# A change to a kernel

A Trainium2 kernel in Tile for eight cores. Each change is traced through the code before it is run; then its result is given, and at the end why.

## The inputs

From the reference program:

~~~python
D_MODEL = 1024
BATCH = 1
SEQ = 512
DEPTH = 1
PLE_DIM = 256
D_MIX = D_MODEL
CONV_WIDTH = D_MIX // 2
CONV_HEADS = 8
POOL_WIDTH = D_MIX - CONV_WIDTH
POOL_WINDOWS = (2, 4, 8, 16)
POOL_GROUP = POOL_WIDTH // len(POOL_WINDOWS)
IN_PROJ_WIDTH = 3 * CONV_WIDTH + POOL_WIDTH
CONV_K = 3
PEER_HEADS = 8
PEER_QDIM = 256
PEER_HALF = PEER_QDIM // 2
N_KEYS = 128
N_EXPERTS = N_KEYS * N_KEYS
PEER_TOPK = 16
TOKEN_BLOCK = 128
EPS = 1e-6
kernel_name = "hybrid_conv_pool_peer_block"
_drawn_inputs = setup_float32
def setup_float32(seed: int = 0) -> dict:
    key = jax.random.key(0)
    ks = jax.random.split(key, 20)
    f32 = jnp.float32
    def nrm(k, shape, scale):
        return jax.random.normal(k, shape, f32) * scale
    def gain(k, shape):
        return 1.0 + 0.05 * jax.random.normal(k, shape, f32)
    return {
        "x": nrm(ks[0], (BATCH, SEQ, D_MODEL), 1.0),
        "p": nrm(ks[1], (DEPTH, BATCH, SEQ, PLE_DIM), 1.0),
        "g_mix": gain(ks[2], (DEPTH, D_MODEL)),
        "w_in": nrm(ks[3], (DEPTH, D_MODEL, IN_PROJ_WIDTH), D_MODEL ** -0.5),
        "conv_w": nrm(ks[4], (DEPTH, CONV_K, CONV_WIDTH), CONV_K ** -0.5),
        "pool_w": nrm(ks[5], (DEPTH, len(POOL_WINDOWS), POOL_GROUP, POOL_GROUP), POOL_GROUP ** -0.5),
        "pool_scale": gain(ks[6], (DEPTH, POOL_WIDTH)),
        "w_o": nrm(ks[7], (DEPTH, D_MIX, D_MODEL), D_MIX ** -0.5),
        "g_ffn": gain(ks[8], (DEPTH, D_MODEL)),
        "w_q": nrm(ks[9], (DEPTH, D_MODEL, PEER_HEADS * PEER_QDIM), D_MODEL ** -0.5),
        "sub_keys": nrm(ks[10], (DEPTH, PEER_HEADS, 2, N_KEYS, PEER_HALF), PEER_HALF ** -0.5),
        "expert_u": nrm(ks[11], (DEPTH, N_EXPERTS, D_MODEL), D_MODEL ** -0.5),
        "expert_v": nrm(ks[12], (DEPTH, N_EXPERTS, D_MODEL), PEER_HEADS ** -0.5),
        "g_ple": gain(ks[13], (DEPTH, D_MODEL)),
        "w_ple_gate": nrm(ks[14], (DEPTH, D_MODEL, D_MODEL), D_MODEL ** -0.5),
        "w_ple_proj": nrm(ks[15], (DEPTH, PLE_DIM, D_MODEL), PLE_DIM ** -0.5),
        "g_final": gain(ks[16], (D_MODEL,)),
    }
def setup_float32(seed=0):
    import zlib
    import numpy as np
    out = dict(_drawn_inputs(seed))
    spreads = {}
    factors = {'g_ple': 7.703}
    for name, (base, spread) in spreads.items():
        noise = np.random.default_rng([zlib.crc32(name.encode()), seed]).standard_normal(out[name].shape)
        drawn = base * np.exp(spread * noise) if base else spread * noise
        out[name] = __import__('jax').numpy.asarray(drawn.astype(out[name].dtype))
    for name, factor in factors.items():
        out[name] = (out[name] * factor).astype(out[name].dtype)
    return out
def setup_inputs():
    return {k: jnp.asarray(v).astype(jnp.bfloat16) for k, v in setup_float32(0).items()}
~~~

## The kernel

This version passes the check below.

~~~python
import numpy as np
import ml_dtypes
import concourse.bass as bass
import concourse.tile as tile
from concourse import mybir
ALU = mybir.AluOpType
ACTF = mybir.ActivationFunctionType
BF = mybir.dt.bfloat16
F32 = mybir.dt.float32
I32 = mybir.dt.int32
G8 = [list(range(8))]
EPS = 1e-6
SEGS = ((0, 1, 16), (1, 1, 8), (2, 2, 5), (4, 4, 3), (8, 8, 1))
NU1 = 7
NXB = 16
NC_ = sum(na * nb for _, na, nb in SEGS)
def input_shard_spec():
    ax = ("core_a", "core_b", "hbm")
    return {
        "p": (None, None, ax, None),
        "conv_w": (None, None, ax),
        "w_q": (None, None, ax),
        "sub_keys": (None, ax, None, None, None),
    }
def _band():
    t = np.arange(512)
    out = np.zeros((8, 128, 5, 128), np.float32)
    for g in range(4):
        hw = 1 << g
        lo = np.clip(t - hw, 0, 512)
        hi = np.clip(t + hw, 0, 512)
        m = ((t[:, None] >= lo[None]) & (t[:, None] < hi[None])) / (hi - lo)[None] - np.eye(512)
        blk = lambda i, j: m[128 * i:128 * i + 128, 128 * j:128 * j + 128]
        tab = np.stack([blk(0, 0), blk(1, 1), blk(3, 3), blk(0, 1), blk(2, 1)], 1)
        out[2 * g:2 * g + 2] = tab[None]
    return out.astype(ml_dtypes.bfloat16).reshape(8, 128, 640)
def kernel(tc, ins, outs):
    nc = tc.nc
    out = outs[0]
    pid = nc.sync.partition_id()
    band_d = nc.inline_tensor(_band(), name="band_tab")
    ident_d = nc.inline_tensor(np.eye(128).astype(ml_dtypes.bfloat16), name="ident_tab")
    pair = (np.arange(128)[:, None] % 64 == np.arange(128)[None] % 64).astype(np.float32)
    pair_d = nc.inline_tensor(pair, name="pair_tab")
    quar = (np.arange(128)[:, None] % 32 == np.arange(128)[None] % 32).astype(np.float32)
    quar_d = nc.inline_tensor(quar, name="quar_tab")
    selT = np.zeros((128, 4, 64), np.float32)
    for c in range(4):
        for r in range(8):
            for q in range(16):
                selT[r * 16 + q, c, 16 * c + q] = 1
    sel_d = nc.inline_tensor(selT.astype(ml_dtypes.bfloat16).reshape(128, 256), name="sel_tab")
    from contextlib import ExitStack
    es = ExitStack()
    with es:
        per = es.enter_context(tc.sbuf_pool(name="per", bufs=1))
        psT = es.enter_context(tc.psum_pool(name="psT", bufs=1))
        psU = es.enter_context(tc.psum_pool(name="psU", bufs=1))
        xu = [psU.tile([128, 512], F32, name=f"xu{b}") for b in range(2)]
        psM = es.enter_context(tc.psum_pool(name="psM", bufs=2))
        psB = es.enter_context(tc.psum_pool(name="psB", bufs=3))
        def mm(shape=(128, 512)):
            return psM.tile(list(shape), F32, name="mm", tag="mm")
        def big(shape=(128, 512), dt=F32):
            return psB.tile(list(shape), dt, name="big", tag="big")
        def tr(shape):
            return psT.tile(list(shape), BF, name="tr", tag="tr")
        dma = nc.sync.dma_start
        ust = es.enter_context(tc.sbuf_pool(name="ust", bufs=7))
        early = tc.sbuf_pool(name="early", bufs=1)
        ea = early.__enter__()
        DEP = mybir.DependencyInfo(mybir.DependencyClass.Sync, mybir.DependencyReason.DATA)
        paced = []
        gate_dma = [None]
        def pdma(lag=4, eng=None, **kw):
            d = (eng or nc.sync).dma_start(**kw)
            if gate_dma[0] is not None:
                after(d, gate_dma[0])
            if len(paced) >= lag:
                tc.add_manual_dep(d.ins, paced[-lag].ins.name, DEP, reason="pacing")
            paced.append(d)
            return d
        def fill(n, prev=None):
            w = big()
            for _ in range(n):
                m = nc.tensor.matmul(w[:], lhsT=warm[:, 0:128], rhs=warm[:], start=True, stop=True)
                if prev is not None:
                    after(m, prev)
            return m
        def after(a, b):
            tc.add_manual_dep(a.ins, b.ins.name, DEP, reason="order")
        ident = per.tile([128, 128], BF, name="ident")
        dma(out=ident[:], in_=ident_d[:, :])
        eps_s = per.tile([128, 2], F32, name="eps_s")
        nc.vector.memset(eps_s[:, 0:1], EPS)
        nc.vector.memset(eps_s[:, 1:2], 4 * EPS)
        rs0 = per.tile([128, 1], F32, name="rs0")
        nc.scalar.activation(out=rs0[:], in_=eps_s[:, 0:1], func=ACTF.Sqrt)
        warm = per.tile([128, 512], BF, name="warm")
        nc.vector.memset(warm[:], 0.0)
        rows = ea.tile([16, 128], BF, name="rows")
        nc.vector.memset(rows[:], 0.0)
        dma(out=rows[0:8, :], in_=ins["g_mix"][0].rearrange("(k d) -> k d", d=128))
        dma(out=rows[8:12, :], in_=ins["pool_scale"][0].rearrange("(k d) -> k d", d=128))
        dma(out=rows[12:15, 0:64], in_=ins["conv_w"][0])
        x_sb = ea.tile([128, 4, 1024], BF, name="x_sb", tag="x8")
        xv = ins["x"][0].rearrange("(b p) d -> p b d", p=128)
        w_in = ea.tile([128, 8, 4, 64], BF, name="w_in")
        wiv = ins["w_in"][0].rearrange("(k d) (s c) -> d k s c", d=128, s=4)
        for j in range(4):
            (nc.scalar.dma_start if j % 2 == 0 else dma)(out=x_sb[:, j, :], in_=xv[:, j, :])
        for j, s in ((0, 1), (1, 0), (3, 3), (2, 2)):
            dma(out=w_in[:, :, j, :], in_=wiv[:, :, s, bass.ds(pid * 64, 64)])
        band = ea.tile([128, 5, 128], BF, name="band")
        pdma(out=band[:].rearrange("p a b -> p (a b)"), in_=band_d[bass.ds(pid, 1), :, :].rearrange("o p f -> (o p) f"))
        pwh = ea.tile([128, 8, 128], BF, name="pwh")
        pdma(out=pwh[64:128, :, :], in_=ins["pool_w"][0].rearrange("g (r c) d -> c (g r) d", c=64))
        x_own = ea.tile([128, 512], BF, name="x_own")
        for hf in range(2):
            pdma(out=x_own[64 * hf:64 * hf + 64, :], in_=ins["x"][0][bass.ds(pid * 64, 64), 512 * hf:512 * hf + 512])
        woc = ea.tile([128, 4, 1024], BF, name="woc")
        wocv = ins["w_o"][0][0:512].rearrange("(r g p) n -> g r p n", r=8, p=16)
        for g in range(4):
            pdma(out=woc[:, g, :], in_=wocv[g])
        wop = ea.tile([128, 4, 1024], BF, name="wop")
        wov = ins["w_o"][0][512:1024].rearrange("(g d) n -> d g n", d=128)
        for g in range(0, 4, 2):
            pdma(out=wop[:, g:g + 2, :], in_=wov[:, g:g + 2, :])
        pair_s = ea.tile([128, 128], F32, name="pair_s")
        rowb = lambda nm, src, lag=4: [pdma(lag=lag, out=nm[64 * hf:64 * hf + 64, :], in_=src[512 * hf:512 * hf + 512].unsqueeze(0).to_broadcast([64, 512])) for hf in range(2)]
        gf = ea.tile([128, 512], BF, name="gf")
        UT = per.tile([128, 16, 4, 128], F32, name="UT", tag="UT")
        uv = ins["expert_u"][0].rearrange("(c i j) d -> c j i d", c=8, j=128)
        us = []
        def load_u(i0, i1):
            for i in range(i0, i1):
                u = ust.tile([128, 1024], BF, name="u", tag="u")
                pdma(lag=99 if i < 7 else 3, out=u[:], in_=uv[bass.ds(pid, 1), :, i, :].rearrange("o p f -> (o p) f"))
                us.append(u)
        load_u(0, 1)
        iok_s = per.tile([128, 128], I32, name="iok_s")
        nc.gpsimd.iota(iok_s[:], pattern=[[1, 128]], base=0, channel_multiplier=0)
        iox_s = per.tile([128, 128, 16], BF, name="iox_s")
        nc.gpsimd.iota(iox_s[:], pattern=[[1, 128], [0, 16]], base=0, channel_multiplier=0, allow_small_or_imprecise_dtypes=True)
        identf = per.tile([128, 128], F32, name="identf")
        nc.gpsimd.tensor_copy(identf[:], ident[:])
        one_s = per.tile([128, 1], F32, name="one_s")
        nc.gpsimd.memset(one_s[:], 1.0)
        ones_f = ea.tile([128, 128], F32, name="ones_f")
        nc.gpsimd.memset(ones_f[:], 1.0)
        def rpow(dst, ssq, n, e=0):
            root = per.tile([128, n], F32, name="root", tag=f"root{n}")
            nc.scalar.activation(out=root[:], in_=ssq, func=ACTF.Sqrt, bias=eps_s[:, e:e + 1])
            nc.vector.reciprocal(dst, root[:])
        fill(7)
        cols_ps = tr((128, 16))
        nc.tensor.transpose(cols_ps[:], rows[:], ident[0:16, 0:16])
        cols = per.tile([128, 16], F32, name="cols")
        nc.vector.tensor_copy(cols[:], cols_ps[:])
        xT = ea.tile([128, 8, 512], BF, name="xT")
        ssq = per.tile([128, 4], F32, name="ssq")
        rstd = per.tile([128, 4], F32, name="rstd")
        row_ps = mm()
        for b in range(4):
            t = big((128, 8, 128), BF)
            for k in range(8):
                xm = nc.tensor.transpose(t[:, k, :], x_sb[:, b, 128 * k:128 * k + 128], ident[:])
            if b < 3:
                fill(3, xm)
            xTb = xT[:, :, 128 * b:128 * b + 128]
            nc.vector.tensor_copy(xTb[:, 0:4, :], t[:, 0:4, :])
            nc.vector.tensor_copy(xTb[:, 4:8, :], t[:, 4:8, :])
            sq = ea.tile([128, 1024], BF, name="sq", tag="sq")
            nc.scalar.activation(out=sq[:], in_=x_sb[:, b, :], func=ACTF.Square, scale=1.0 / 32, accum_out=ssq[:, b:b + 1])
        for b in (0, 1, 3, 2):
            wv = w_in[:, :, b, :]
            (nc.gpsimd if b % 2 else nc.vector).tensor_tensor(out=wv, in0=wv, in1=cols[:, 0:8].unsqueeze(2).to_broadcast([128, 8, 64]), op=ALU.mult)
        rpow(rstd[:], ssq[:], 4)
        cb_ps = mm()
        for k in range(8):
            cbm = nc.tensor.matmul(cb_ps[:], lhsT=w_in[:, k, 0:2, :].rearrange("p s c -> p (s c)"), rhs=xT[:, k, :], start=(k == 0), stop=(k == 7))
        fr = [cbm]
        def fchain(m):
            after(m, fr[0])
            fr[0] = m
        v_ps = big((128, 512))
        def v_mm(ks):
            for k in ks:
                fchain(nc.tensor.matmul(v_ps[:], lhsT=w_in[:, k, 2:4, :].rearrange("p s c -> p (s c)"), rhs=xT[:, k, :], start=(k == 0), stop=(k == 7)))
        v_mm(range(0, 4))
        for b in range(4):
            dgb = ea.tile([128, 128], F32, name="dgb", tag="dgb", bufs=4)
            nc.vector.tensor_scalar(out=dgb[:], in0=ones_f[:], scalar1=rstd[:, b:b + 1], scalar2=None, op0=ALU.mult)
            fchain(nc.tensor.transpose(row_ps[:, 128 * b:128 * b + 128], dgb[:], identf[:]))
        row = ea.tile([128, 512], F32, name="row")
        row2 = ea.tile([64, 512], F32, name="row2")
        nc.scalar.activation(out=row2[:], in_=row_ps[0:64, :], func=ACTF.Square)
        nc.scalar.activation(out=row[:], in_=row_ps[:], func=ACTF.Copy)
        v_mm(range(4, 8))
        uT = ea.tile([128, 512], BF, name="uT")
        nc.scalar.activation(out=uT[64:128, :], in_=v_ps[64:128, :], func=ACTF.Copy)
        c_sb = ea.tile([64, 512], F32, name="c_sb")
        nc.vector.tensor_tensor(out=c_sb[:], in0=row2[:], in1=cb_ps[0:64, :], op=ALU.mult)
        z = ea.tile([64, 514], BF, name="z")
        nc.gpsimd.memset(z[:, 0:1], 0.0)
        nc.gpsimd.memset(z[:, 513:514], 0.0)
        zm = nc.vector.tensor_tensor(out=z[:, 1:513], in0=c_sb[:], in1=v_ps[0:64, :], op=ALU.mult)
        fchain(fill(2))
        u_ps = tr((128, 4, 64))
        for b in range(4):
            fchain(nc.tensor.transpose(u_ps[:, b, :], uT[64:128, 128 * b:128 * b + 128], ident[64:128, 64:128]))
        u_sb = ea.tile([128, 4, 64], BF, name="u_sb")
        usm = nc.vector.tensor_tensor(out=u_sb[:], in0=u_ps[:], in1=rstd[:].unsqueeze(2).to_broadcast([128, 4, 64]), op=ALU.mult)
        after(usm, zm)
        b_sb = ea.tile([64, 512], F32, name="b_sb")
        after(nc.vector.tensor_tensor(out=b_sb[:], in0=row[64:128, :], in1=cb_ps[64:128, :], op=ALU.mult), usm)
        dg = ea.tile([64, 3, 64], BF, name="dg")
        for k in range(3):
            nc.gpsimd.tensor_scalar(out=dg[:, k, :], in0=ident[0:64, 0:64], scalar1=cols[0:64, 12 + k:13 + k], scalar2=None, op0=ALU.mult)
        pb0 = ea.tile([128, 4], F32, name="pb0")
        nc.gpsimd.partition_broadcast(pb0[:], identf[0:1, 0:4])
        yc_ps = mm()
        for k in range(3):
            fchain(nc.tensor.matmul(yc_ps[0:64, :], lhsT=dg[:, k, :], rhs=z[:, k:k + 512], start=(k == 0), stop=(k == 2)))
        yp_ps = big((128, 512))
        for b in range(4):
            steps = [(b, 0 if b == 0 else 2 if b == 3 else 1)]
            if b > 0:
                steps.append((b - 1, 3))
            if b < 3:
                steps.append((b + 1, 4))
            for n, (src, tb) in enumerate(steps):
                ym = nc.tensor.matmul(yp_ps[64:128, 128 * b:128 * b + 128], lhsT=u_sb[:, src, :], rhs=band[:, tb, :],
                                      start=(n == 0), stop=(n == len(steps) - 1))
                fchain(ym)
        yT = ea.tile([128, 512], BF, name="yT")
        nc.scalar.activation(out=yT[64:128, :], in_=yp_ps[64:128, :], func=ACTF.Copy)
        nc.vector.tensor_tensor(out=yT[0:64, :], in0=b_sb[:], in1=yc_ps[0:64, :], op=ALU.mult)
        gate_dma[0] = fill(1, ym)
        load_u(1, 3)
        rowb(gf, ins["g_ffn"][0], 99)
        pdma(lag=99, out=pair_s[:], in_=pair_d[:, :])
        load_u(3, 7)
        wq = ea.tile([128, 4, 2, 256], BF, name="wq")
        wqv = ins["w_q"][0].rearrange("(q p e) n -> p q e n", q=4, e=2)
        for q in range(4):
            pdma(lag=99, out=wq[:, q, :, :], in_=wqv[:, q, :, :])
        sk = per.tile([128, 2, 128], BF, name="sk")
        h_ps = mm()
        xom = nc.tensor.matmul(h_ps[:], lhsT=ident[:], rhs=x_own[:], start=True, stop=False, skip_group_check=True)
        after(xom, gate_dma[0])
        fr[0] = xom
        fchain(fill(3, xom))
        yTo = ea.tile([128, 8, 64], BF, name="yTo")
        yTc = ea.tile([128, 4, 64], BF, name="yTc")
        with tc.collective(replica_groups=G8, shared_outs=[yTo[64:128], yTc[:]], sems=2) as cc:
            inc = cc.remote_dma_broadcast_einops(yTc[:], yT[0:64, :], remote_sem=cc.sems[1], rearrange="R (g p) (S t) -> S (R p) g t", sizes={"p": 16})
            inc2 = cc.remote_dma_broadcast_einops(yTo[64:128], yT[64:128, :], remote_sem=cc.sems[0], rearrange="R p (S t) -> S p R t")
            cc.wait_inc(cc.sems[1], inc, acquire=[yTc[:]])
            cc.wait_inc(cc.sems[0], inc2, acquire=[yTo[64:128]])
        py_ps = big((128, 4, 64))
        def conv_mm(rs):
            for r in rs:
                for hf in range(2):
                    fchain(nc.tensor.matmul(h_ps[64 * hf:64 * hf + 64, :], lhsT=yTc[:, r, :], rhs=woc[:, r, 512 * hf:512 * hf + 512],
                                            start=False, stop=False, skip_group_check=True))
        conv_mm((0, 1))
        for g in range(4):
            for rr in range(2):
                fchain(nc.tensor.matmul(py_ps[:, g, :], lhsT=pwh[64:128, 2 * g + rr, :], rhs=yTo[64:128, 2 * g + rr, :], start=(rr == 0), stop=(rr == 1)))
        conv_mm((2, 3))
        yP = ea.tile([128, 4, 64], BF, name="yP")
        nc.vector.tensor_tensor(out=yP[:], in0=py_ps[:], in1=cols[:, 8:12].unsqueeze(2).to_broadcast([128, 4, 64]), op=ALU.mult)
        for g in range(4):
            for hf in range(2):
                hm = nc.tensor.matmul(h_ps[64 * hf:64 * hf + 64, :], lhsT=yP[:, g, :], rhs=wop[:, g, 512 * hf:512 * hf + 512],
                                 start=False, stop=(g == 3), skip_group_check=True)
        def row_rstd(src, nm, mat=pair_s, tie=lambda m: None, half=False, ps=None):
            s1 = per.tile([128, 1], F32, name="s1" + nm)
            sq = per.tile([128, 512], BF, name="sq2", tag="sq2")
            nc.scalar.activation(out=sq[:, 0:src.shape[-1]], in_=src, func=ACTF.Square, scale=(2.0 if half else 1.0) / 32, accum_out=s1[:])
            sp = ps() if ps else psT.tile([128, 1], F32, name="sp", tag="tr")
            m = nc.tensor.matmul(sp[:, 0:1], lhsT=mat[:], rhs=s1[:], start=True, stop=True)
            tie(m)
            r = per.tile([128, 1], F32, name="r" + nm)
            rpow(r[:], sp[:, 0:1], 1, 1 if half else 0)
            return r, m
        r2, spm = row_rstd(h_ps[:], "ffn")
        hg = per.tile([128, 512], F32, name="hg")
        nc.vector.tensor_tensor(out=hg[:], in0=gf[:], in1=h_ps[:], op=ALU.mult)
        h = per.tile([128, 512], F32, name="h")
        nc.scalar.activation(out=h[:], in_=h_ps[:], func=ACTF.Copy)
        hq = [per.tile([128, 256], F32, name=f"hq{g}") for g in range(2)]
        for g in range(2):
            for qd in range(4):
                dma(out=hq[g][32 * qd:32 * qd + 32, :], in_=h[64 * (qd // 2) + 32 * g:64 * (qd // 2) + 32 * g + 32, 256 * (qd % 2):256 * (qd % 2) + 256])
        xn2 = per.tile([128, 512], BF, name="xn2")
        nc.vector.tensor_scalar(out=xn2[:], in0=hg[:], scalar1=r2[:], scalar2=None, op0=ALU.mult)
        dma(out=sk[:], in_=ins["sub_keys"][0, 0].rearrange("p n c -> n p c"))
        XR = per.tile([128, 4, 1024], BF, name="XR", tag="Vb")
        for hf in range(2):
            dma(out=XR[0:128:32, :, 512 * hf:512 * hf + 512], in_=xn2[64 * hf + 48:64 * hf + 64, :])
        t = psT.tile([128, 2, 128], F32, name="trf", tag="tr")
        for c in range(2):
            xm = nc.tensor.transpose(t[:, c, :], xn2[:].bitcast(F32)[:, 128 * c:128 * c + 128], identf[:])
        xn2T = per.tile([128, 2, 2, 64], F32, name="xn2T")
        nc.vector.tensor_copy(xn2T[:].rearrange("p h c t -> p c h t"), t[:].rearrange("p c (h t) -> p c h t", h=2))
        X2 = [per.tile([128, 8, 128], BF, name=f"X2{n}") for n in range(4)]
        with tc.collective(replica_groups=G8, shared_outs=[x[:] for x in X2], sems=4) as cc:
            xb = xn2T[:].rearrange("p h c t -> p (h c t)").bitcast(BF)
            for n in range(4):
                inc = cc.remote_dma_broadcast_einops(X2[n][:], xb[:, 128 * n:128 * n + 128], remote_sem=cc.sems[n], repeat="R p f -> S p R f")
                cc.wait_inc(cc.sems[n], inc, acquire=[X2[n][:]])
        X2v = [x[:].rearrange("p r (t e) -> p r t e", e=2) for x in X2]
        def xk(k):
            return X2v[k // 2][:, :, :, k % 2]
        aH = per.tile([128, 3, 16, 8, 16], BF, name="aH")
        UTb = UT[:].rearrange("p i q j -> p (i q j)").bitcast(BF).rearrange("p (i q j e) -> p i q j e", i=16, q=4, e=2)
        pe_last = [None]
        def chain(m):
            if pe_last[0] is not None:
                after(m, pe_last[0])
            pe_last[0] = m
        act_last = [None]
        def achain(m):
            if act_last[0] is not None:
                after(m, act_last[0])
            act_last[0] = m
        v_last = [None]
        def vchain(m):
            if v_last[0] is not None:
                after(m, v_last[0])
            v_last[0] = m
        def u_block(i, prev=None):
            t = xu[i % 2][:].rearrange("p (q j) -> p q j", q=4)
            for q in range(4):
                um = m = nc.tensor.transpose(t[:, q, :], us[i][:].bitcast(F32)[:, 128 * q:128 * q + 128], identf[:])
                if prev is None:
                    chain(m)
                else:
                    after(m, prev)
            if i == 5:
                nc.vector.tensor_copy(UT[:, i, :, :], t)
            else:
                m = nc.scalar.copy(UT[:, i, :, :], t)
                if prev is None:
                    achain(m)
            return um
        def h_block(i, mid=None):
            hp = mm()
            for k in range(8):
                if k == 4 and mid is not None:
                    mid()
                m = nc.tensor.matmul(hp[:, 0:384].rearrange("p (r t) -> p r t", r=8), lhsT=UTb[:, i, k // 2, :, k % 2], rhs=xk(k)[:, :, 0:48],
                                     start=(k == 0), stop=(k == 7))
                chain(m)
            achain(nc.scalar.activation(out=aH[:, :, i, :, :].rearrange("p c r q -> p r c q"), in_=hp[:, 0:384].rearrange("p (r c q) -> p r c q", r=8, c=3), func=ACTF.Gelu_apprx_tanh))
        for i in range(NU1):
            um = u_block(i, hm if i < 2 else spm if i < 4 else xm)
        skT = per.tile([128, 2, 128], BF, name="skT")
        t = tr((128, 2, 128))
        qm0 = None
        q_ps = [mm(), big()]
        for kh in range(4):
            for p in range(2):
                for k in range(2 * kh, 2 * kh + 2):
                    m = qm = nc.tensor.matmul(q_ps[p][:].rearrange("p (r t) -> p r t", r=8), lhsT=wq[:, k // 2, k % 2, 128 * p:128 * p + 128],
                                     rhs=xk(k), start=(k == 0), stop=(k == 7))
                    chain(m)
                    qm0 = qm if k == 0 and p == 0 else qm0
                    if qm0 is qm:
                        after(qm, um)
        early.__exit__(None, None, None)
        late = es.enter_context(tc.sbuf_pool(name="late", bufs=1, reuse_waits="tile"))
        qT = late.tile([128, 2, 512], BF, name="qT", tag="Gr2")
        Xb = []
        def spread(n):
            for _ in range(n):
                t_ = len(Xb)
                if t_ < 16:
                    Xb.append(late.tile([128, 1024], BF, name=f"Xb{t_}", tag="Xb", bufs=NXB))
                    nc.gpsimd.partition_broadcast(Xb[t_][:], XR[32 * (t_ // 4):32 * (t_ // 4) + 1, t_ % 4, :])
        spread(NXB)
        gate_dma[0] = qm0
        for p in range(2):
            chain(nc.tensor.transpose(t[:, p, :], sk[:, p, :], ident[:]))
        nc.vector.tensor_copy(skT[:], t[:])
        load_u(7, 14)
        sel = per.tile([128, 4, 64], BF, name="sel")
        pdma(lag=2, out=sel[:].rearrange("p a b -> p (a b)"), in_=sel_d[:, :])
        V = per.tile([128, 12, 1024], BF, name="V")
        Vb = per.tile([128, 4, 1024], BF, name="Vb", tag="Vb")
        vv = ins["expert_v"][0].rearrange("(c i j) d -> c j i d", c=8, j=128)
        def load_v(i0, i1):
            for i in range(i0, i1):
                pdma(lag=4, out=V[:, i, :] if i < 12 else Vb[:, i - 12, :], in_=vv[bass.ds(pid, 1), :, i, :].rearrange("o p f -> (o p) f"))
        load_v(0, 11)
        load_u(14, 16)
        load_v(11, 16)
        pT_in = per.tile([64, 256], BF, name="pT_in")
        pdma(lag=2, out=pT_in[:], in_=ins["p"][0, 0])
        rowq = lambda nm, src: [pdma(lag=2, out=nm[32 * qd:32 * qd + 32, :], in_=src[256 * qd:256 * qd + 256].unsqueeze(0).to_broadcast([32, 256])) for qd in range(4)]
        gpleB = per.tile([128, 256], BF, name="gpleB")
        rowq(gpleB, ins["g_ple"][0])
        gfinB = per.tile([128, 256], BF, name="gfinB")
        rowq(gfinB, ins["g_final"])
        quar_s = per.tile([128, 128], F32, name="quar_s")
        pdma(lag=2, out=quar_s[:], in_=quar_d[:, :])
        sp = late.tile([128, 2, 4, 128], F32, name="sp", tag="sp")
        def s_block(p):
            s_ps = big((128, 4, 128))
            for b in range(4):
                m = nc.tensor.matmul(s_ps[:, b, :], lhsT=qT[:, p, 128 * b:128 * b + 128], rhs=skT[:, p, :], start=True, stop=True)
                chain(m)
            nc.vector.scalar_tensor_tensor(out=sp[:, p, :, :].bitcast(I32), in0=s_ps[:].bitcast(I32), scalar=-128,
                                           in1=iok_s[:].unsqueeze(1).to_broadcast([128, 4, 128]), op0=ALU.bitwise_and, op1=ALU.bitwise_or)
        qT_ev = []
        for p in range(2):
            qT_ev.append(nc.scalar.activation(out=qT[:, p, :].rearrange("c (b S q) -> c S b q", S=8, b=4), in_=q_ps[p][:].rearrange("c (S b q) -> c S b q", S=8, b=4), func=ACTF.Copy))
        for i in range(6):
            if i + 3 >= NU1:
                u_block(i + 3)
            if i == 0:
                h_block(0, mid=lambda: s_block(0))
                s_block(1)
            else:
                h_block(i)
        v16 = per.tile([128, 8, 16], F32, name="v16")
        for p in range(2):
            for b in range(4):
                m = 2 * b + p
                nc.vector.max(out=v16[:, m, 0:8], in_=sp[:, p, b, :])
                nc.vector.match_replace(out=sp[:, p, b, :], in_to_replace=v16[:, m, 0:8], in_values=sp[:, p, b, :], imm_value=-3.0e38)
                nc.vector.max(out=v16[:, m, 8:16], in_=sp[:, p, b, :])
        v4 = v16[:].rearrange("a (b p) k -> a b p k", p=2)
        code = per.tile([128, 2, 4, 16], I32, name="code")
        vi = v16[:].bitcast(I32).rearrange("a (b p) k -> a b p k", p=2)
        nc.vector.tensor_scalar(out=code[:, 0, :, :], in0=vi[:, :, 0, :], scalar1=127, scalar2=7, op0=ALU.bitwise_and, op1=ALU.logical_shift_left)
        nc.vector.tensor_scalar(out=code[:, 1, :, :], in0=vi[:, :, 1, :], scalar1=127, scalar2=None, op0=ALU.bitwise_and)
        cs = per.tile([128, 4, NC_], F32, name="cs")
        cd = per.tile([128, 4, NC_], I32, name="cd")
        o = 0
        for a0, na, nb in SEGS:
            def bc(x0, x1):
                return (x0[:, :, a0:a0 + na].unsqueeze(3).to_broadcast([128, 4, na, nb]),
                        x1[:, :, 0:nb].unsqueeze(2).to_broadcast([128, 4, na, nb]))
            i0, i1 = bc(v4[:, :, 0, :], v4[:, :, 1, :])
            nc.vector.tensor_tensor(out=cs[:, :, o:o + na * nb].rearrange("p b (x y) -> p b x y", x=na), in0=i0, in1=i1, op=ALU.add)
            i0, i1 = bc(code[:, 0, :, :], code[:, 1, :, :])
            nc.vector.tensor_tensor(out=cd[:, :, o:o + na * nb].rearrange("p b (x y) -> p b x y", x=na), in0=i0, in1=i1, op=ALU.bitwise_or)
            o += na * nb
        cmx = per.tile([128, 4], F32, name="cmx")
        mx = nc.vector.tensor_copy(cmx[:], cs[:, :, 0])
        nc.vector.scalar_tensor_tensor(out=cs[:], in0=cs[:], scalar=1.0, in1=cmx[:].unsqueeze(2).to_broadcast([128, 4, NC_]),
                                       op0=ALU.subtract, op1=ALU.subtract)
        nc.vector.scalar_tensor_tensor(out=cs[:].bitcast(I32), in0=cs[:].bitcast(I32), scalar=-16384, in1=cd[:],
                                       op0=ALU.bitwise_and, op1=ALU.bitwise_or)
        tv = per.tile([128, 4, 16], F32, name="tv")
        for b in range(4):
            nc.vector.max(out=tv[:, b, 0:8], in_=cs[:, b, :])
            nc.vector.match_replace(out=cs[:, b, :], in_to_replace=tv[:, b, 0:8], in_values=cs[:, b, :], imm_value=-3.0e38)
            nc.vector.max(out=tv[:, b, 8:16], in_=cs[:, b, :])
        tvi = tv[:].bitcast(I32)
        ij = per.tile([128, 2, 4, 16], I32, name="ij")
        nc.vector.tensor_scalar(out=ij[:, 0, :, :], in0=tvi, scalar1=7, scalar2=127, op0=ALU.logical_shift_right, op1=ALU.bitwise_and)
        nc.vector.tensor_scalar(out=ij[:, 1, :, :], in0=tvi, scalar1=127, scalar2=None, op0=ALU.bitwise_and)
        tc_ = per.tile([128, 4, 16], F32, name="tc_")
        nc.vector.tensor_scalar(out=tc_[:].bitcast(I32), in0=tvi, scalar1=-16384, scalar2=8192, op0=ALU.bitwise_and, op1=ALU.bitwise_or)
        ex = per.tile([128, 4, 16], F32, name="ex")
        nc.scalar.activation(out=ex[:], in_=tc_[:], func=ACTF.Exp, bias=one_s[:])
        zs = per.tile([128, 4], F32, name="zs")
        nc.vector.reduce_sum(out=zs[:], in_=ex[:], axis=mybir.AxisListType.X)
        rz = per.tile([128, 4], F32, name="rz")
        nc.vector.reciprocal(rz[:], zs[:])
        L = per.tile([128, 4, 3, 16], BF, name="L")
        nc.vector.tensor_copy(L[:, :, 0:2, :], ij[:].rearrange("p v b k -> p b v k"))
        nc.vector.tensor_tensor(out=L[:, :, 2, :], in0=ex[:], in1=rz[:].unsqueeze(2).to_broadcast([128, 4, 16]), op=ALU.mult)
        LT = per.tile([48, 8, 4, 16], BF, name="LT")
        t = tr((48, 4, 128))
        def lt_block():
            for b in range(4):
                m = nc.tensor.transpose(t[:, b, :], L[:, b, :, :].rearrange("p v k -> p (v k)"), ident[:])
                chain(m)
        u_block(9)
        h_block(6)
        u_block(10)
        h_block(7, mid=lt_block)
        nc.vector.tensor_copy(LT[:].rearrange("p S b q -> p b S q"), t[:].rearrange("p b (S q) -> p b S q", S=8))
        hhl = [per.tile([128, 2, 256], BF, name=f"hhl{g}") for g in range(2)]
        for g in range(2):
            nc.vector.tensor_copy(hhl[g][:, 0, :], hq[g][:])
            nc.vector.tensor_tensor(out=hhl[g][:, 1, :], in0=hq[g][:], in1=hhl[g][:, 0, :], op=ALU.subtract)
        LTo = per.tile([128, 3, 64], BF, name="LTo")
        with tc.collective(replica_groups=G8, shared_outs=[LTo[:]], sems=1) as cc:
            inc = cc.remote_dma_broadcast_einops(LTo[:], LT[:].rearrange("p S b q -> p (S b q)"), remote_sem=cc.sems[0],
                                                 rearrange="R (v k) (S t) -> S (R k) v t", sizes={"k": 16, "v": 3})
            cc.wait_inc(cc.sems[0], inc, acquire=[LTo[:]])
        idf = per.tile([128, 16], F32, name="idf")
        nc.vector.scalar_tensor_tensor(out=idf[:], in0=LTo[:, 0, 48:64], scalar=128.0, in1=LTo[:, 1, 48:64], op0=ALU.mult, op1=ALU.add)
        idx = per.tile([128, 16], I32, name="idx")
        nc.vector.tensor_copy(idx[:], idf[:])
        gw = per.tile([128, 16], F32, name="gw")
        nc.vector.tensor_copy(gw[:], LTo[:, 2, 48:64])
        Gz = per.tile([128, 16, 32], BF, name="Gz")
        nc.gpsimd.memset(Gz[:], 0.0)
        hs = per.tile([128, 16], F32, name="hs")
        gact = per.tile([128, 16], F32, name="gact")
        Ug, Vg = [], []
        def fetch(dst, tab, t):
            nc.gpsimd.indirect_dma_start(out=dst, out_offset=None, in_=ins[tab][0], in_offset=bass.IndirectOffsetOnAxis(ap=idx[:, t:t + 1], axis=0))
        def fetch_u(n=1):
            for _ in range(n):
                if len(Ug) < 16:
                    g = ust.tile([128, 1024], BF, name="u", tag="u")
                    fetch(g[:], "expert_u", len(Ug))
                    Ug.append(g)
        vslot = []
        def fetch_v(n=1):
            for _ in range(n):
                t = len(Vg)
                if t < 16:
                    if t % 2 == 0:
                        tag = ("A", "A", "B", "B", "Gs", "Gs", "A0", "sp")[t // 2]
                        vslot.append(late.tile([128, 2, 1024], BF, name=f"vg{t}", tag=tag, bufs=2 if tag in ("A", "B", "Gs") else 1))
                    dst = vslot[-1][:, t % 2, :]
                    fetch(dst, "expert_v", t)
                    Vg.append(dst)
        def token_dot(t):
            m = nc.vector.scalar_tensor_tensor(out=Xb[t][:], in0=Xb[t][:], scalar=1.0, in1=Ug[t][:], op0=ALU.mult, op1=ALU.mult, accum_out=hs[:, t:t + 1])
            after(m, pe_last[0])
            vchain(m)
            fetch_u()
            if t > 8:
                fetch_v(2)
            if t % 8 == 7:
                sl = slice(t - 7, t + 1)
                achain(nc.scalar.activation(out=gact[:, sl], in_=hs[:, sl], func=ACTF.Gelu_apprx_tanh))
                gz = Gz[:].rearrange("p t m -> p (t m)")[:, 33 * (t - 7) + 16:33 * t + 17:33]
                nc.vector.tensor_tensor(out=gz, in0=gact[:, sl], in1=gw[:, sl], op=ALU.mult)
        def tokens():
            for t in range(16):
                token_dot(t)
                yield
        toks = tokens()
        Gr = [late.tile([128, 8, 256], BF, name=f"Gr{c}") for c in range(3)]
        Pc = [g[:].rearrange("p r f -> p (r f)")[:, 0:1024] for g in Gr]
        def gate_mul(c, parts=1):
            n = 16 // parts
            for i in range(0, 16, n):
                av = aH[:, c, i:i + n, :, :]
                vchain(nc.vector.tensor_tensor(out=av, in0=av, in1=Gr[c][:, :, 16 * i:16 * i + 16 * n].rearrange("p r (i t) -> p i r t", t=16), op=ALU.mult))
        def v_steps(c):
            P = reuse[:, 14336 + 1024 * (c % 2):15360 + 1024 * (c % 2)]
            for hf in range(2):
                vp = big()
                for i in range(16):
                    m = nc.tensor.matmul(vp[:], lhsT=aH[:, c, i, :, :].rearrange("p r q -> p (r q)"), rhs=(V[:, i, 512 * hf:512 * hf + 512] if i < 12 else Vb[:, i - 12, 512 * hf:512 * hf + 512]),
                                         start=(i == 0), stop=(i == 15))
                    chain(m)
                    if i == 15:
                        if hf == 0 and c < 2:
                            vchain(nc.vector.tensor_copy(P[:, 0:512], vp[:]))
                        else:
                            achain(nc.scalar.activation(out=P[:, 512 * hf:512 * hf + 512], in_=vp[:], func=ACTF.Copy))
                    yield P
        step = [0]
        def run(g, n=99):
            for _ in range(n):
                if next(g, None) is None:
                    return
                step[0] += 1
                if step[0] % 4 == 0:
                    next(toks, None)
        def send(c):
            P = reuse[:, 14336 + 1024 * (c % 2):15360 + 1024 * (c % 2)]
            w = 512 if c == 2 else 1024
            with tc.collective(replica_groups=G8, shared_outs=[Pc[c]], sems=1024 // w) as cc:
                for n in range(1024 // w):
                    inc = cc.remote_dma_broadcast_einops(Pc[c][:, w * n:w * n + w], P[:, w * n:w * n + w], remote_sem=cc.sems[n], rearrange="R (S q) f -> S (R q) f")
                    cc.wait_inc(cc.sems[n], inc, acquire=[Pc[c][:, w * n:w * n + w]])
        with tc.collective(replica_groups=G8, shared_outs=[g[:] for g in Gr], sems=3) as cc:
            def grid(c):
                A0 = late.tile([128, 128, 16], BF, name="A0", tag="A0", bufs=1)
                A = late.tile([128, 128, 16], BF, name="A", tag="A", bufs=2)
                B = late.tile([128, 128, 16], BF, name="B", tag="B", bufs=2)
                def bcl(v):
                    return LTo[:, v, 16 * c:16 * c + 16].unsqueeze(1).to_broadcast([128, 128, 16])
                nc.vector.tensor_tensor(out=A0[:], in0=iox_s[:], in1=bcl(0), op=ALU.is_equal)
                nc.vector.tensor_tensor(out=A[:], in0=A0[:], in1=bcl(2), op=ALU.mult)
                nc.vector.tensor_tensor(out=B[:], in0=iox_s[:], in1=bcl(1), op=ALU.is_equal)
                Gs = late.tile([128, 8, 256], BF, name="Gs", tag="Gs", bufs=2)
                Gsv = Gs[:].rearrange("p r (i t) -> p (r i) t", t=16)
                for q in range(4):
                    gp = big((128, 4, 128))
                    for tt in range(4):
                        m = nc.tensor.matmul(gp[:, tt, :], lhsT=B[:, :, 4 * q + tt], rhs=A[:, :, 4 * q + tt], start=True, stop=True)
                        chain(m)
                    achain(nc.scalar.activation(out=Gsv[:, :, 4 * q:4 * q + 4], in_=gp[:].rearrange("p t i -> p i t"), func=ACTF.Copy))
                    if q == 3:
                        inc = cc.remote_dma_broadcast_einops(Gr[c][:], Gs[:], remote_sem=cc.sems[c], rearrange="R p S f -> S p R f")
                        cc.wait_inc(cc.sems[c], inc, acquire=[Gr[c][:]])
                    yield
            subs = (x for c in range(3) for x in grid(c))
            for i in range(8, 16):
                if i + 3 < 16:
                    u_block(i + 3)
                h_block(i, mid=(lambda: next(subs, None)) if i > 9 else None)
                if i > 9:
                    next(subs, None)
                fetch_u(2 if i < 10 else 1)
            for _ in subs:
                pass
            reuse = per.tile([128, 16384], BF, name="reuse", tag="UT")
            gate_mul(0, 4)
            v0 = v_steps(0)
            run(v0, 24)
            gate_mul(1)
            run(v0)
        wpp = reuse[:, 0:2048].rearrange("p (k n) -> p k n", k=2)
        pdma(out=wpp, in_=ins["w_ple_proj"][0].rearrange("(k d) n -> d k n", d=128))
        wg = reuse[:, 2048:10240].rearrange("p (q e n) -> p q e n", q=4, e=2)
        wgv = ins["w_ple_gate"][0].rearrange("(q p e) n -> p q e n", q=4, e=2)
        for q in range(4):
            for e in range(2):
                pdma(lag=2, out=wg[:, q, e, :], in_=wgv[:, q, e, :])
        send(0)
        v1 = v_steps(1)
        run(v1, 20)
        t = tr((128, 2, 64))
        for k in range(2):
            chain(nc.tensor.transpose(t[:, k, :], pT_in[:, 128 * k:128 * k + 128], ident[0:64, 0:64]))
        ppT = per.tile([128, 2, 64], BF, name="ppT")
        nc.vector.tensor_copy(ppT[:], t[:])
        run(v1, 4)
        gate_mul(2)
        run(v1)
        send(1)
        fetch_v(16)
        v2 = v_steps(2)
        run(v2, 8)
        pphq = []
        for g in range(2):
            pp_ps = big((128, 256))
            for k in range(2):
                for qd in range(4):
                    chain(nc.tensor.matmul(pp_ps[32 * qd:32 * qd + 32, :], lhsT=ppT[:, k, 32 * g:32 * g + 32], rhs=wpp[:, k, 256 * qd:256 * qd + 256],
                                           start=(k == 0), stop=(k == 1), tile_position=(0, 32 * qd)))
            pph = late.tile([128, 256], BF, name=f"pph{g}")
            nc.vector.tensor_scalar(out=pph[:], in0=pp_ps[:], scalar1=0.5, scalar2=None, op0=ALU.mult)
            pphq.append(pph)
        fin = reuse[:, 10240:14336].rearrange("p (h f) -> p h f", h=4)
        def add_h(o, g):
            for n in range(2):
                chain(nc.tensor.matmul(o[:], lhsT=ident[:], rhs=hhl[g][:, n, :], start=(n == 0), stop=False, skip_group_check=True))
        def add_p(o, c, w, last):
            for qd in range(4):
                chain(nc.tensor.matmul(o[32 * qd:32 * qd + 32, :], lhsT=sel[:, w, 0:32], rhs=Pc[c][:, 256 * qd:256 * qd + 256],
                                       start=False, stop=last, skip_group_check=True, tile_position=(0, 32 * qd)))
        def finish(o, g, idle):
            hb = late.tile([128, 256], BF, name=f"hb{g}", tag="hb")
            nc.vector.tensor_tensor(out=hb[:], in0=gpleB[:], in1=o[:], op=ALU.mult)
            s1m = idle(0)
            t = psT.tile([128, 128], F32, name="trf", tag="tr")
            chain(nc.tensor.transpose(t[:], hb[:].bitcast(F32), identf[:]))
            hT = late.tile([128, 128], F32, name=f"hT{g}", tag="hT")
            nc.vector.tensor_copy(hT[:], t[:])
            r3, _ = row_rstd(o[:], f"ple{g}", mat=quar_s, tie=chain, half=True, ps=big)
            hTv = hT[:].bitcast(BF).rearrange("p (q m e) -> p q m e", q=4, e=2)
            h2p = late.tile([128, 256], BF, name=f"h2p{g}", tag="h2p")
            nc.vector.tensor_tensor(out=h2p[:], in0=pphq[g][:], in1=o[:], op=ALU.add)
            idle(1)
            gt_ps = mm((128, 256))
            for k in range(8):
                for qo in range(4):
                    chain(nc.tensor.matmul(gt_ps[32 * qo:32 * qo + 32, :], lhsT=hTv[:, k // 2, :, k % 2], rhs=wg[:, k // 2, k % 2, 256 * qo:256 * qo + 256],
                                           start=(k == 0), stop=(k == 7), tile_position=(0, 32 * qo)))
            th = late.tile([128, 256], BF, name=f"th{g}", tag="th")
            nc.scalar.activation(out=th[:], in_=gt_ps[:], func=ACTF.Tanh, scale=r3[:])
            nc.vector.tensor_tensor(out=th[:], in0=th[:], in1=pphq[g][:], op=ALU.mult)
            h3 = late.tile([128, 256], BF, name=f"h3{g}", tag="h3")
            nc.vector.tensor_tensor(out=h3[:], in0=th[:], in1=h2p[:], op=ALU.add)
            hg_ = late.tile([128, 256], BF, name=f"hg{g}", tag="hg")
            nc.vector.tensor_tensor(out=hg_[:], in0=h3[:], in1=gfinB[:], op=ALU.mult)
            idle(2)
            r4, _ = row_rstd(h3[:], f"fin{g}", mat=quar_s, tie=chain, ps=big)
            res = late.tile([128, 256], BF, name=f"res{g}")
            nc.vector.tensor_scalar(out=res[:], in0=hg_[:], scalar1=r4[:], scalar2=None, op0=ALU.mult)
            return res
        def gather(cc, g, res):
            incs = []
            for hf in range(2):
                for qd in range(4):
                    inc = cc.remote_dma_broadcast_einops(fin[:, 2 * g + hf, 256 * qd:256 * qd + 256], res[32 * qd + 16 * hf:32 * qd + 16 * hf + 16, :],
                                                         remote_sem=cc.sems[4 * g + 2 * hf + qd // 2], repeat="R p f -> S (R p) f")
                    incs.append(inc)
            for n in range(4):
                cc.wait_inc(cc.sems[4 * g + n], incs[2 * n] + incs[2 * n + 1], acquire=[fin[:, 2 * g + n // 2, 512 * (n % 2):512 * (n % 2) + 512]])
        o_ps = mm((128, 256))
        add_h(o_ps, 0)
        add_p(o_ps, 0, 0, False)
        run(v2, 1)
        add_p(o_ps, 1, 1, True)
        resA = finish(o_ps, 0, lambda n: run(v2, (4, 5, 9)[n]))
        run(v2)
        for _ in toks:
            pass
        oB_ps = mm((128, 256))
        add_h(oB_ps, 1)
        for t in range(16):
            for qd in range(4):
                chain(nc.tensor.matmul(oB_ps[32 * qd:32 * qd + 32, :], lhsT=Gz[:, t, :], rhs=Vg[t][:, 256 * qd:256 * qd + 256],
                                       start=False, stop=False, skip_group_check=True, tile_position=(0, 32 * qd)))
        send(2)
        with tc.collective(replica_groups=G8, shared_outs=[fin], sems=8) as cc:
            gather(cc, 0, resA)
            add_p(oB_ps, 2, 0, True)
            def idle(n):
                for _ in range((1, 1, 0)[n]):
                    chain(fill(1))
            gather(cc, 1, finish(oB_ps, 1, idle))
        for g in range(2):
            ov = out[0].rearrange("(r c t) f -> c r t f", r=8, c=4)
            for n in range(4):
                cols = slice(512 * (n % 2), 512 * (n % 2) + 512)
                dma(out=ov[2 * g + n // 2][:, :, cols], in_=fin[:, 2 * g + n // 2, cols])
~~~

## The check

Each version is built for the chip and then run in the instruction-level simulator with its race detector on. The run must end, and the outputs must be finite and agree with the reference within bounds. A version can fail by a data race, a semaphore race, a deadlock, NaN or inf, wrong values, a read of memory that it has not written, or a refusal by the build. The simulator fills memory that was never written with NaN and refuses most reads of bytes that still belong to an earlier tile. Tile gives a tile its slot at its first write; tiles of one tag take their slots in the order in which the code first writes them, while other ready work may be reordered; a deadlock over slots is found when the kernel is built.

## Change 1, to the kernel above

~~~diff
--- before.py
+++ after.py
@@ -148,9 +148,11 @@
         nc.gpsimd.memset(one_s[:], 1.0)
         ones_f = ea.tile([128, 128], F32, name="ones_f")
         nc.gpsimd.memset(ones_f[:], 1.0)
-        def rpow(dst, ssq, n, e=0):
+        def rpow(dst, ssq, n, e=0, tab=False):
             root = per.tile([128, n], F32, name="root", tag=f"root{n}")
-            nc.scalar.activation(out=root[:], in_=ssq, func=ACTF.Sqrt, bias=eps_s[:, e:e + 1])
+            m = nc.scalar.activation(out=root[:], in_=ssq, func=ACTF.Sqrt, bias=eps_s[:, e:e + 1])
+            if tab:
+                achain(m)
             nc.vector.reciprocal(dst, root[:])
         fill(7)
         cols_ps = tr((128, 16))
@@ -275,15 +277,19 @@
             for hf in range(2):
                 hm = nc.tensor.matmul(h_ps[64 * hf:64 * hf + 64, :], lhsT=yP[:, g, :], rhs=wop[:, g, 512 * hf:512 * hf + 512],
                                  start=False, stop=(g == 3), skip_group_check=True)
+        def table(f):
+            achain(nc.scalar.activation(out=rs0[:], in_=eps_s[:, 0:1], func=f))
         def row_rstd(src, nm, mat=pair_s, tie=lambda m: None, half=False, ps=None):
             s1 = per.tile([128, 1], F32, name="s1" + nm)
             sq = per.tile([128, 512], BF, name="sq2", tag="sq2")
-            nc.scalar.activation(out=sq[:, 0:src.shape[-1]], in_=src, func=ACTF.Square, scale=(2.0 if half else 1.0) / 32, accum_out=s1[:])
+            m = nc.scalar.activation(out=sq[:, 0:src.shape[-1]], in_=src, func=ACTF.Square, scale=(2.0 if half else 1.0) / 32, accum_out=s1[:])
+            if ps:
+                achain(m)
             sp = ps() if ps else psT.tile([128, 1], F32, name="sp", tag="tr")
             m = nc.tensor.matmul(sp[:, 0:1], lhsT=mat[:], rhs=s1[:], start=True, stop=True)
             tie(m)
             r = per.tile([128, 1], F32, name="r" + nm)
-            rpow(r[:], sp[:, 0:1], 1, 1 if half else 0)
+            rpow(r[:], sp[:, 0:1], 1, 1 if half else 0, ps is not None)
             return r, m
         r2, spm = row_rstd(h_ps[:], "ffn")
         hg = per.tile([128, 512], F32, name="hg")
@@ -511,27 +517,36 @@
         def fetch_u(n=1):
             for _ in range(n):
                 if len(Ug) < 16:
-                    g = ust.tile([128, 1024], BF, name="u", tag="u")
-                    fetch(g[:], "expert_u", len(Ug))
+                    t = len(Ug)
+                    if t < 7 or t == 15:
+                        g = ust.tile([128, 1024], BF, name="u", tag="u")[:]
+                    else:
+                        if t % 2:
+                            tag = ("sp", "A0", "A", "B")[(t - 7) // 2]
+                            uslot.append(late.tile([128, 2, 1024], BF, name=f"ug{t}", tag=tag, bufs=2 if tag in ("A", "B") else 1))
+                        g = uslot[-1][:, (t + 1) % 2, :]
+                    fetch(g, "expert_u", t)
                     Ug.append(g)
-        vslot = []
+        vslot, uslot = [], []
         def fetch_v(n=1):
             for _ in range(n):
                 t = len(Vg)
                 if t < 16:
-                    if t % 2 == 0:
-                        tag = ("A", "A", "B", "B", "Gs", "Gs", "A0", "sp")[t // 2]
-                        vslot.append(late.tile([128, 2, 1024], BF, name=f"vg{t}", tag=tag, bufs=2 if tag in ("A", "B", "Gs") else 1))
-                    dst = vslot[-1][:, t % 2, :]
+                    if t < 4:
+                        if t % 2 == 0:
+                            vslot.append(late.tile([128, 2, 1024], BF, name=f"vg{t}", tag="Gs", bufs=2))
+                        dst = vslot[-1][:, t % 2, :]
+                    else:
+                        dst = late.tile([128, 1024], BF, name=f"vg{t}", tag="Xb", bufs=NXB)[:]
                     fetch(dst, "expert_v", t)
                     Vg.append(dst)
         def token_dot(t):
-            m = nc.vector.scalar_tensor_tensor(out=Xb[t][:], in0=Xb[t][:], scalar=1.0, in1=Ug[t][:], op0=ALU.mult, op1=ALU.mult, accum_out=hs[:, t:t + 1])
+            m = nc.vector.scalar_tensor_tensor(out=Xb[t][:], in0=Xb[t][:], scalar=1.0, in1=Ug[t], op0=ALU.mult, op1=ALU.mult, accum_out=hs[:, t:t + 1])
             after(m, pe_last[0])
             vchain(m)
-            fetch_u()
-            if t > 8:
-                fetch_v(2)
+            if t >= 4:
+                fetch_u()
+                fetch_v(2 if t < 8 else 1)
             if t % 8 == 7:
                 sl = slice(t - 7, t + 1)
                 achain(nc.scalar.activation(out=gact[:, sl], in_=hs[:, sl], func=ACTF.Gelu_apprx_tanh))
@@ -569,7 +584,7 @@
                 if next(g, None) is None:
                     return
                 step[0] += 1
-                if step[0] % 4 == 0:
+                if step[0] % 5 == 0:
                     next(toks, None)
         def send(c):
             P = reuse[:, 14336 + 1024 * (c % 2):15360 + 1024 * (c % 2)]
@@ -607,13 +622,16 @@
                 h_block(i, mid=(lambda: next(subs, None)) if i > 9 else None)
                 if i > 9:
                     next(subs, None)
-                fetch_u(2 if i < 10 else 1)
+                fetch_u(min(2, 9 - len(Ug)))
+                if i > 10:
+                    next(toks)
             for _ in subs:
                 pass
+            fetch_u(6)
             reuse = per.tile([128, 16384], BF, name="reuse", tag="UT")
             gate_mul(0, 4)
             v0 = v_steps(0)
-            run(v0, 24)
+            run(v0, 13)
             gate_mul(1)
             run(v0)
         wpp = reuse[:, 0:2048].rearrange("p (k n) -> p k n", k=2)
@@ -625,19 +643,21 @@
                 pdma(lag=2, out=wg[:, q, e, :], in_=wgv[:, q, e, :])
         send(0)
         v1 = v_steps(1)
-        run(v1, 20)
+        run(v1, 16)
         t = tr((128, 2, 64))
         for k in range(2):
             chain(nc.tensor.transpose(t[:, k, :], pT_in[:, 128 * k:128 * k + 128], ident[0:64, 0:64]))
         ppT = per.tile([128, 2, 64], BF, name="ppT")
         nc.vector.tensor_copy(ppT[:], t[:])
-        run(v1, 4)
         gate_mul(2)
         run(v1)
         send(1)
         fetch_v(16)
         v2 = v_steps(2)
         run(v2, 8)
+        for _ in toks:
+            pass
+        table(ACTF.Sqrt)
         pphq = []
         for g in range(2):
             pp_ps = big((128, 256))
@@ -665,6 +685,7 @@
             hT = late.tile([128, 128], F32, name=f"hT{g}", tag="hT")
             nc.vector.tensor_copy(hT[:], t[:])
             r3, _ = row_rstd(o[:], f"ple{g}", mat=quar_s, tie=chain, half=True, ps=big)
+            table(ACTF.Tanh)
             hTv = hT[:].bitcast(BF).rearrange("p (q m e) -> p q m e", q=4, e=2)
             h2p = late.tile([128, 256], BF, name=f"h2p{g}", tag="h2p")
             nc.vector.tensor_tensor(out=h2p[:], in0=pphq[g][:], in1=o[:], op=ALU.add)
@@ -675,7 +696,8 @@
                     chain(nc.tensor.matmul(gt_ps[32 * qo:32 * qo + 32, :], lhsT=hTv[:, k // 2, :, k % 2], rhs=wg[:, k // 2, k % 2, 256 * qo:256 * qo + 256],
                                            start=(k == 0), stop=(k == 7), tile_position=(0, 32 * qo)))
             th = late.tile([128, 256], BF, name=f"th{g}", tag="th")
-            nc.scalar.activation(out=th[:], in_=gt_ps[:], func=ACTF.Tanh, scale=r3[:])
+            achain(nc.scalar.activation(out=th[:], in_=gt_ps[:], func=ACTF.Tanh, scale=r3[:]))
+            table(ACTF.Sqrt)
             nc.vector.tensor_tensor(out=th[:], in0=th[:], in1=pphq[g][:], op=ALU.mult)
             h3 = late.tile([128, 256], BF, name=f"h3{g}", tag="h3")
             nc.vector.tensor_tensor(out=h3[:], in0=th[:], in1=h2p[:], op=ALU.add)
@@ -702,8 +724,6 @@
         add_p(o_ps, 1, 1, True)
         resA = finish(o_ps, 0, lambda n: run(v2, (4, 5, 9)[n]))
         run(v2)
-        for _ in toks:
-            pass
         oB_ps = mm((128, 256))
         add_h(oB_ps, 1)
         for t in range(16):
~~~

### Trace

1. The hunks, in order.
- `rpow` gains `tab`; when true, its Sqrt goes through `achain`.
- `table(f)` is new: an activation from `eps_s` into `rs0`. `row_rstd` chains its Square when `ps` is given and passes `tab`.
- `fetch_u`: rows 0..6 and 15 keep tag `u`; rows 7..14 go in pairs to `sp`, `A0`, `A`, `B`.
- `fetch_v`: rows 0..3 go in pairs to `Gs`; rows 4..15 go singly to `Xb`.
- `token_dot`: `in1=Ug[t]`; fetches begin at t = 4.
- `run` draws a token every 5 steps instead of 4.
- The block loop fetches `min(2, 9 - len(Ug))` rows and calls `next(toks)` for i > 10; `fetch_u(6)` follows; `run(v0, 13)`.
- `run(v1, 16)` replaces 20; `run(v1, 4)` goes; the token drain moves before `table(ACTF.Sqrt)`.
- `finish` gets two `table` calls and a chained Tanh; the old drain after `run(v2)` goes.

2. Names and closures. `rpow` and `row_rstd` mention `achain`, defined later. The early calls, `rpow(rstd[:], ssq[:], 4)` and `row_rstd(h_ps[:], "ffn")`, have `tab=False` and `ps=None`, so they never reach it. `table` is first called long after `achain` exists. `uslot` is assigned before the first `fetch_u`, in the block loop. Every `Ug` entry is already an access pattern, so dropping `[:]` in `token_dot` agrees.

3. Half indices in `fetch_u`. At t = 7 the tag is "sp" (index 0) and the half is 8 % 2 = 0; t = 8 opens no tile and takes half 1. t = 9 opens "A0", t = 11 "A", t = 13 "B", and t = 14 takes half 1 of "B". Each tile is [128, 2, 1024] BF, 4096 bytes; `sp` is 2·4·128·4 = 4096 bytes and `A0` 128·16·2 = 4096 bytes. No tag grows, and the `Xb` rows are 2048 bytes as before.

4. Fetch counts. Lengths of `Ug` after each loop trip: i = 8: 2; 9: 4; 10: 6; 11: 8; 12: 9; afterwards `min` gives 0. Tokens 0..4 run at i = 11..15. Token 4 fetches row 9, so the length is 10, and `fetch_u(6)` brings it to 16. Token 0 at i = 11 finds eight rows present in the list; no dot indexes past it.

5. Tag `u`, 7 slots. After us[0..15], row k for k < 7 takes the slot of us[9 + k]. Row 5 is fetched at i = 10 but us[14] is transposed at i = 11; row 6 is fetched at i = 11 but us[15] is transposed at i = 12. Can this lock up? The blocks 14 and 15 depend on `us`, `xu`, and the PE and ACT chains, none of which needs row 5 or 6 of `Ug`. The tokens that read those rows are token 5 and 6, after the loop. The fetches wait for the slot while the transposes remain ready. Row 15 follows Ug[0]'s slot, freed by token 0 at i = 11. No cycle.

6. Tags `A0`, `A`, `B`, `sp`. Does row 9 get written before grid 2's `A0`? Trips i = 10..15 each call `next(subs)` twice, 12 calls for 3 grids of 4 yields. Grid 2 begins at the ninth call, in i = 14's `mid`; token 4 at i = 15 comes after the twelfth. So row 9 follows grid 2's `A0`, whose only reader is the multiply into `A`. Rows 11 and 13 come in `fetch_u(6)`, after all three `A` and `B`; they take the slots freed by grid 1's matmuls. `sp` has its last reader in the `max` calls, long before row 7. Order holds everywhere.

7. Tag `Gs`, 2 slots. Token 4 fetches V rows 0 and 1 after the twelfth call, thus after `Gs` of grid 2 and its send are written. Row 0 takes grid 1's slot and row 2 grid 2's. This happens inside the open collective; can a sent `Gs` be released there? Grid 2's own `Gs` needs grid 0's slot within that same collective, so a release at the send's end is already necessary and reached. The wait for a sent tile depends on no later fetch.

8. Tag `Xb`, 16 slots. V counts: token 4: 2; 5: 4; 6: 6; 7: 8; then one each, 16 at token 15. V row k ≥ 4 takes the slot of Xb[k − 4]. At token 6, rows 4 and 5 take Xb[0] and Xb[1], whose dots are done; at token 15, row 15 takes Xb[11]. The `out=Xb[t]` write and both reads belong to the same dot, so the release covers them.

9. Token steps. Steps 5 and 10 in `run(v0, 13)` give tokens 5, 6; steps 15, 20, 25, 30 give 7..10; v1 covers steps 33..64 with 35, 40, 45 giving 11..13 and 50, 55 giving 14, 15. All 16 dots are traced before `send(1)`, so `fetch_v(16)` finds nothing and the moved drain draws no token. `Gz` is written at tokens 7 and 15, before the matmuls on `Gz[:, t, :]`. The first slice is 16:248:33 and the second 280:512:33, eight entries each.

10. Moved gates. `gate_mul(1)` after 13 steps of v0 reads `Gr[1]`, acquired by the grid's `wait_inc`, and writes `aH[:, 1]`, which v0 does not read. `gate_mul(2)` now precedes v1's second half and writes `aH[:, 2]` only. `send(0)` lands in `Gr[0]` after `gate_mul(0)`; `send(1)` and `send(2)` still follow their gates. No overwrite of an unread gate.

11. The new ACT chain in `finish`. Edges: Square, Sqrt, `table(Tanh)`, the v2 copy in `idle(1)`, Tanh, `table(Sqrt)`, Square, Sqrt. Could the v2 copy block a bank that Sqrt needs? Live `big` tiles at the first `row_rstd` are one `vp` and `sp`, two of three. The copy at v2 step 16 waits behind Sqrt, whose matmul is chained before the remaining v2 matmuls. The next `vp` needs a third bank, which is free after `pp_ps`. Every edge points backwards in code, so with that bank free the chain terminates.

12. Values and legality. `table` evaluates Sqrt or Tanh on EPS into a [128, 1] F32 tile on ScalarE, which nobody reads; repeated writes are on one engine and are tracked. The Trainium skill's ScalarE page says sets are loaded per switch, so these calls affect when a load falls. Tanh's scale operand and its input are unchanged.

13. Weighing. The riskiest new access is V row 0 into a `Gs` slot inside the collective, closed by the twelfth `next(subs)` preceding token 4 and by grid 2 already needing such a release. Next is row 6 ahead of us[15], closed by the independence of `u_block(15)`. No fault follows from the printed lines; the forecast is that the version runs to the end with right values.

Verdict before the run: it passes the check (chance of passing: 86 in 100).

### Result

The version passed the check.

## Why change 1 passed

A near version deadlocked:

~~~text
concourse.bass_interp.DeadlockException: Deadlock detected!
Tile reuse_1101 (needed by I-1175, InstDMACopy from kernel.py::76) is waiting for a slot of tag 'UT' of pool 'per' (bufs=1); all of that tag's slots are held by UT_160.
Tile A0_1033 (needed by I-1036, InstTensorTensor from kernel.py::604) is waiting for a slot of tag 'A0' (without tag= or offset=, a tile's tag is its name) of pool 'late' (bufs=1); all of that tag's slots are held by ug9_981.
[cut]
~~~

From that version to this one:

~~~diff
--- before.py
+++ after.py
@@ -545,8 +545,7 @@
             after(m, pe_last[0])
             vchain(m)
-            if t == 0:
+            if t >= 4:
                 fetch_u()
-            elif t < 13:
-                fetch_v()
+                fetch_v(2 if t < 8 else 1)
             if t % 8 == 7:
                 sl = slice(t - 7, t + 1)
@@ -624,9 +623,10 @@
                 if i > 9:
                     next(subs, None)
-                fetch_u(2)
+                fetch_u(min(2, 9 - len(Ug)))
                 if i > 10:
                     next(toks)
             for _ in subs:
                 pass
+            fetch_u(6)
             reuse = per.tile([128, 16384], BF, name="reuse", tag="UT")
             gate_mul(0, 4)
~~~

The place easiest to break is tag `A0`, which has one slot and two kinds of user: the grids' `A0` and the pair tile opened for expert row 9. The rule comes from the description of the check and from the message: tiles of a tag are first written in code order, and the next one waits until the holder is released.

`next(subs, None)` runs twice per trip for i = 10..15, so grid 2 starts at call 9, inside `h_block(14)`. In the near version `fetch_u(2)` had no cap at nine rows. Eight rows were listed after the fetch at i = 11 and token 0 then added row 8, so row 9 was opened at i = 12, ahead of grid 2's `A0`.

That tile is released only after dots 9 and 10. Those dots come after the loop, and `after(m, pe_last[0])` puts them behind grid 2's matmuls, which need the `A` computed from the blocked `A0`. This is the message's `A0_1033` held by `ug9_981`. The `h_block` matmuls chained behind grid 2's still have to read `UT_160`, so `reuse_1101` waits too.

Here `fetch_u(min(2, 9 - len(Ug)))` stops at row 8. Row 9 is opened by token 4 at i = 15, after call 12, and the rest by `fetch_u(6)` after the grids. Every grid tile then precedes the row tile of its tag.

On a chip. No chip run of this version is shown, and a pass in the simulator leaves that open.

The trace in hindsight. The forecast was right. Step 6 decided it, with step 4's counts: lengths 2, 4, 6, 8, 9 for i = 8..12, then 10 at token 4 and 16 after `fetch_u(6)`; grid 2 begins at the ninth `next(subs)` and row 9 follows the twelfth. These recount correctly, as do the `Xb` slots of step 8 and the token steps of step 9. Step 13 ranked V row 0 in `Gs` as the riskiest access, while the near run broke at `A0`, which step 6 had closed. The pass settles steps 5, 7 and 11 for the build and simulator: the early rows of tag `u`, the `Gs` release inside the open collective, and the longer ScalarE chain do not lock up. No step rested on left-out lines.

To carry over. When prefetched rows are moved into the slots of a tag that a later loop trip still uses, count at which trip each row tile is first written against the last loop tile of that tag. With one slot, a row tile that comes first must not depend for its release on work behind that loop tile.
